# A change to a kernel

A Trainium2 kernel in Tile. Each change is traced through the code before it is run; then its result is given, and at the end why.

## The inputs

From the reference program:

~~~python
D_MODEL = 1024
BATCH = 1
SEQ = 256
DEPTH = 2
GRID_W = 64
CTX_LEN = 256
N_MIXERS = 2
N_A = (DEPTH + 1) // 2
N_B = DEPTH // 2
N_MOD = 9
D_FF = 2816
CONV_DIM = D_MODEL
CONV_W = 3
MLA_HEADS = 8
QK_NOPE = 128
QK_ROPE = 64
QK_HEAD = QK_NOPE + QK_ROPE
V_HEAD = 128
Q_LORA = 256
KV_LORA = 128
ROPE_BASE = 10000.0
QK_SCALE = QK_HEAD ** -0.5
Q_BLOCK = 128
EPS = 1e-6
kernel_name = "hybrid_shortconv_mla_macaron_dit"
_drawn_inputs = setup_inputs
def setup_inputs(seed: int = 0) -> dict:
    key = jax.random.key(seed)
    ks = jax.random.split(key, 24)
    f32 = jnp.float32
    def nrm(k, shape, scale):
        return jax.random.normal(k, shape, f32) * scale
    def gain(k, shape):
        return 1.0 + 0.1 * jax.random.normal(k, shape, f32)
    D = D_MODEL
    return {
        "x": nrm(ks[0], (BATCH, SEQ, D), 1.0),
        "c": nrm(ks[1], (BATCH, D), 1.0),
        "ctx": nrm(ks[2], (BATCH, CTX_LEN, D), 1.0),
        "c_ctx": nrm(ks[3], (D,), 1.0),
        "w_mod": nrm(ks[4], (DEPTH, D, N_MOD * D), 0.5 * D ** -0.5),
        "b_mod": nrm(ks[5], (DEPTH, N_MOD * D), 0.02),
        "g_norm": gain(ks[6], (DEPTH, 3, D)),
        "ffn_w1": nrm(ks[7], (DEPTH, 2, D, D_FF), D ** -0.5),
        "ffn_w3": nrm(ks[8], (DEPTH, 2, D, D_FF), D ** -0.5),
        "ffn_w2": nrm(ks[9], (DEPTH, 2, D_FF, D), D_FF ** -0.5),
        "sc_w_in": nrm(ks[10], (N_A, D, 3 * CONV_DIM), D ** -0.5),
        "sc_conv": nrm(ks[11], (N_A, CONV_W, CONV_DIM), CONV_W ** -0.5),
        "sc_w_out": nrm(ks[12], (N_A, CONV_DIM, D), CONV_DIM ** -0.5),
        "mla_w_a": nrm(ks[13], (N_B, D, Q_LORA + KV_LORA + QK_ROPE), D ** -0.5),
        "mla_g_qa": gain(ks[14], (N_B, Q_LORA)),
        "mla_w_uq": nrm(ks[15], (N_B, Q_LORA, MLA_HEADS * QK_HEAD), Q_LORA ** -0.5),
        "mla_g_kva": gain(ks[16], (N_B, KV_LORA)),
        "mla_w_ukv": nrm(ks[17], (N_B, KV_LORA, MLA_HEADS * (QK_NOPE + V_HEAD)), KV_LORA ** -0.5),
        "mla_g_q": gain(ks[18], (N_B, QK_HEAD)),
        "mla_g_k": gain(ks[19], (N_B, QK_HEAD)),
        "mla_w_o": nrm(ks[20], (N_B, MLA_HEADS * V_HEAD, D), (MLA_HEADS * V_HEAD) ** -0.5),
    }
def setup_inputs(seed=0):
    import zlib
    import numpy as np
    out = dict(_drawn_inputs(seed))
    spreads = {}
    factors = {'ctx': 3.897, 'mla_g_qa': 8.0, 'mla_g_kva': 8.0, 'mla_g_q': 8.0, 'mla_g_k': 8.0}
    for name, (base, spread) in spreads.items():
        noise = np.random.default_rng([zlib.crc32(name.encode()), seed]).standard_normal(out[name].shape)
        drawn = base * np.exp(spread * noise) if base else spread * noise
        out[name] = __import__('jax').numpy.asarray(drawn.astype(out[name].dtype))
    for name, factor in factors.items():
        out[name] = (out[name] * factor).astype(out[name].dtype)
    return out
~~~

## The kernel

This version passes the check below. Parts that the changes do not touch are left out, as marked.

~~~python
# ... lines 1 to 4 stand in the diff
from concourse import mybir
from concourse._compat import with_exitstack
F32 = mybir.dt.float32
F32R = mybir.dt.float32r
AF = mybir.ActivationFunctionType
ALU = mybir.AluOpType
AX = mybir.AxisListType
P = 128
D = 1024
ND = D // P
NLAT = 256
NCTX = 256
T = NLAT + NCTX
DEPTH = 2
NMOD = 9
DFF = 2816
NF = DFF // P
PARTS = ((0, 7), (7, 14), (14, 22))
GMAX = 8
HEADS = 8
QK_NOPE = 128
QK_ROPE = 64
QK_HEAD = QK_NOPE + QK_ROPE
V_HEAD = 128
Q_LORA = 256
# ... lines 30 to 36 stand in the diff
GRID_W = 64
ROPE_BASE = 10000.0
LAT = (0, NLAT)
CTX = (NLAT, T)
ALL = (0, T)
V_BMOD = 0
V_GN = V_BMOD + DEPTH * NMOD * ND
V_CONV = V_GN + DEPTH * 3 * ND
V_GQA = V_CONV + 3 * ND
V_GKVA = V_GQA + 2
V_GQN = V_GKVA + 1
V_GKN = V_GQN + 1
V_GQR = V_GKN + 1
V_GKR = V_GQR + 64
V_N = V_GKR + 64
NB = 3
RAWB = 2
MODB = 4
EARLY = ("gh", "gl", None, "gh")
NROW = 16
CP = 32
MOD_US = 8.0
WCOLS = 16 * P
NZ = NLAT + 2
ZCUT = 3
class Kern:
    def __init__(self, ctx, tc, a, out):
        self.ctx, self.tc, self.nc, self.a, self.out = ctx, tc, tc.nc, a, out
        pool = lambda name, bufs=1, **k: ctx.enter_context(tc.tile_pool(name=name, bufs=bufs, **k))
        self.const = pool("const")
        self.big = pool("big")
        self.wp = pool("wp", NB)
        self.rawp = pool("rawp", RAWB)
        self.tmp = pool("tmp", 2)
        self.psum = pool("psum", 8, space=bass.MemoryType.PSUM)
        self.n = 0
# ... lines 73 to 78 stand in the diff
        a = self.a
        u = []
        def ffn(l, s):
            for i, (f0, f1) in enumerate(PARTS):
                for f in range(f0, f1):
                    u.append((a["w13"][l, s, f], 16 * P))
                for d in range(ND // 2):
                    u.append((a[f"w2_{i}"][l, s, d], 2 * (f1 - f0) * P))
        ffn(0, 0)
        for ch in range(ND):
            u.append((a["cin_cu"][ch], 16 * P))
            u.append((a["cin_b"][ch], 8 * P))
        for i in range(ND // 2):
            u.append((a["cout"][i], 16 * P))
        ffn(0, 1)
        ffn(1, 0)
        u.append((a["waq"], ND * Q_LORA))
        u.append((a["wak"], ND * KR_N))
        for i in range(2):
            u.append((a["wuq"][i], HEADS * QK_HEAD))
        u.append((a["wukv"], 16 * P))
        for i in range(ND // 2):
            u.append((a["wo"][i], 16 * P))
        ffn(1, 1)
        self.units = u
        self.raw = {}
        self.ready = {}
# ... lines 106 to 116 stand in the diff
        return [self.wp.tile([P, WCOLS], F32R, tag=t, name=self.nm(t)) for t in ("wh", "wl")]
    def conv_unit(self, j, fine=False):
        if j >= len(self.units):
            return
        n = self.units[j][1]
        self.dma_to(j + 1)
        raw = self.raw.pop(j)
        h, l = self.wslot()
        step = n // (4 if fine else 2) // P * P
        for b0 in range(0, n, step):
            b1 = min(b0 + step, n)
            self.nc.scalar.copy(h[:, b0:b1], raw[:, b0:b1])
            self.nc.vector.tensor_tensor(
                l[:, b0:b1], raw[:, b0:b1], h[:, b0:b1].bitcast(F32), ALU.subtract
            )
        self.ready[j] = (h, l)
        if not self.hold:
            self.dma_to(j + 1 + RAWB)
    def take(self):
        i = self.pos
        self.pos += 1
        return (i,) + self.ready.pop(i)
    def done(self, u, fine=False):
        self.conv_unit(u[0] + NB, fine)
    def mm3(self, ps, c, u, b, x, k, start, stop):
        _, wh, wl = u
        xh, xl = x
        o = ps[:, c[0]:c[1]]
        b = slice(b * P, (b + 1) * P)
        mm = self.nc.tensor.matmul
        mm(o, wh[:, b], xh[:, k, c[0]:c[1]], start=start, stop=False)
        mm(o, wl[:, b], xh[:, k, c[0]:c[1]], start=False, stop=False)
        mm(o, wh[:, b], xl[:, k, c[0]:c[1]], start=False, stop=stop)
    def group(self, ps, c, u, b0, x, ks):
        for n, k in enumerate(ks):
            self.mm3(ps, c, u, b0 + k, x, k, n == 0, n == len(ks) - 1)
    def split(self, src, h, l, scale=None):
        if scale is None:
            self.nc.scalar.copy(h, src)
            self.nc.vector.tensor_tensor(l, src, h.bitcast(F32), ALU.subtract)
        else:
            self.nc.scalar.activation(h, src, AF.Copy, scale=scale)
            self.nc.vector.scalar_tensor_tensor(l, src, scale, h.bitcast(F32), ALU.mult, ALU.subtract)
    def mod_setup(self):
# ... lines 161 to 164 left out
        for l in range(DEPTH):
            for js in ((0, 1), (2,), (3, 4), (5,), (6, 7), (8,)):
                for c in range(ND):
                    for j in js:
                        self.mod_order.append((l, j, c))
# ... lines 170 to 173 left out
    def mod_dma_to(self, j):
        while self.mod_dma < min(j, len(self.mod_order)):
            i = self.mod_dma
            if i < 16 and EARLY[i // 4]:
                if i % 4 == 0:
                    self.early = self.big.tile([P, 4, D], F32, tag=EARLY[i // 4], name=self.nm("early"))
                t = self.early[:, i % 4, :]
            else:
                t = self.gp.tile([P, D], F32, tag="wm", name=self.nm("wm"), bufs=MODB)
            self.nc.sync.dma_start(t, self.a["wmod"][i])
            self.mod_tiles[i] = t
            self.mod_dma += 1
    def mod_step(self):
        if self.mod_pos >= len(self.mod_order):
            return
        nc = self.nc
        i = self.mod_pos
        self.mod_pos += 1
        l, j, c = self.mod_order[i]
        m = j * ND + c
        b = self.vec[:, V_BMOD + l * NMOD * ND + m:V_BMOD + l * NMOD * ND + m + 1]
        self.mod_dma_to(i + 1)
        w = self.mod_tiles.pop(i)
        for cond in range(2):
            o = self.mod[:, l, m, cond:cond + 1]
            junk = self.gp.tile([P, D], F32, tag="junk", name=self.nm("junk"), bufs=1)
            ins = nc.vector.tensor_tensor_reduce(
                junk, w, self.crow[:, cond, :], 1.0, 0.0, ALU.mult, ALU.add, o
            )
            self.tc.keep_in_program_order(ins)
        if not self.hold:
            self.mod_dma_to(i + 1 + MODB)
        src, dst = self.mod[:, l, m, :], self.fin[:, l, m, :]
        if j in (1, 4, 7):
            g = V_GN + (l * 3 + j // 3) * ND + c
            nc.vector.tensor_scalar(dst, src, b, 1.0, ALU.add, ALU.add)
            nc.vector.tensor_scalar(dst, dst, self.vec[:, g:g + 1], None, ALU.mult)
        elif j in (2, 8):
            nc.vector.tensor_scalar(dst, src, b, 0.5, ALU.add, ALU.mult)
        else:
            nc.vector.tensor_scalar(dst, src, b, None, ALU.add)
    def mod_rows(self, g):
        nc = self.nc
        ws = [self.mod_tiles.pop(4 * g + q) for q in range(4)]
        pr = self.mmps()
        for k in range(ND):
            for q, w in enumerate(ws):
# ... lines 221 to 232 stand in the diff
            nc.vector.tensor_tensor(dst, src[:, :, j, 0:2], v(V_BMOD + m), ALU.add)
            if j:
                nc.vector.scalar_tensor_tensor(dst, dst, 1.0, v(V_GN + 2 * g), ALU.add, ALU.mult)
    def mod_need(self, l, js):
        need = max(i for i, (a, j, c) in enumerate(self.mod_order) if a == l and j in js)
        while self.mod_pos <= need:
            self.mod_step()
    def f(self, l, j, c, cond):
        return self.fin[:, l, j * ND + c, cond:cond + 1]
    def bg(self, us, quiet=False):
        self.credit += us
        n = 0
        while self.credit >= MOD_US and not quiet and n < 3:
            self.credit -= MOD_US
            self.mod_step()
            n += 1
    def rsqrt(self, ss, n, w, out):
        nc = self.nc
        y = self.tmp.tile([P, T], F32, tag="t0", name=self.nm("ry"))
        m = self.tmp.tile([P, T], F32, tag="t1", name=self.nm("rm"))
        nc.scalar.activation(y[:, :w], ss, AF.Ln, bias=self.eps, scale=1.0 / n)
        nc.scalar.activation(y[:, :w], y[:, :w], AF.Exp, scale=-0.5)
        nc.vector.tensor_scalar(m[:, :w], ss, -0.5 / n, -0.5 * EPS, ALU.mult, ALU.add)
        q = self.tmp.tile([P, T], F32, tag="t2", name=self.nm("rq"), bufs=1)
        nc.vector.tensor_tensor(q[:, :w], y[:, :w], y[:, :w], ALU.mult)
        nc.vector.tensor_tensor(q[:, :w], q[:, :w], m[:, :w], ALU.mult)
        nc.vector.scalar_tensor_tensor(out, q[:, :w], 1.5, y[:, :w], ALU.add, ALU.mult)
    def square_acc(self, d, c):
        nc = self.nc
        sq = self.tmp.tile([P, T], F32, tag="sq", name=self.nm("sq"))
# ... lines 263 to 265 left out
        if d == 0:
            nc.gpsimd.tensor_copy(self.acc[:, c[0]:c[1]], sq[:, c[0]:c[1]])
        else:
            nc.gpsimd.tensor_tensor(
                self.acc[:, c[0]:c[1]], self.acc[:, c[0]:c[1]], sq[:, c[0]:c[1]], ALU.add
            )
        return sq
    def norm_stats(self, c, sq):
        nc = self.nc
        ss = self.mmps()
        o = ss[:, c[0]:c[1]]
        nc.tensor.matmul(o, self.ones, self.acc[:, c[0]:c[1]], start=True, stop=False)
        nc.tensor.matmul(o, self.ones, sq[:, c[0]:c[1]], start=False, stop=True)
        return ss
    def norm_apply(self, ss, c, l, j0, cond):
        w = c[1] - c[0]
        r = self.tmp.tile([P, T], F32, tag="rstd", name=self.nm("rstd"))
        self.rsqrt(ss[:, c[0]:c[1]], D, w, r[:, :w])
        for k in range(ND):
            self.norm_chunk(r[:, :w], c, l, j0, cond, k)
        return r[:, :w]
    def norm_chunk(self, r, c, l, j0, cond, k, t=None):
        nc = self.nc
        w = c[1] - c[0]
        if t is None:
            t = self.tmp.tile([P, T], F32, tag="t0", name=self.nm("nt"))[:, :w]
            nc.vector.tensor_tensor(t, self.h[:, k, c[0]:c[1]], r, ALU.mult)
        u = self.tmp.tile([P, T], F32, tag="t1", name=self.nm("nu"))[:, :w]
        sh, a = self.f(l, j0, k, cond), self.f(l, j0 + 1, k, cond)
        yh, yl = self.yh[:, k, c[0]:c[1]], self.yl[:, k, c[0]:c[1]]
        nc.scalar.activation(yh, t, AF.Identity, bias=sh, scale=a)
        nc.vector.tensor_scalar(u, t, a, sh, ALU.mult, ALU.add)
        nc.vector.tensor_tensor(yl, u, yh.bitcast(F32), ALU.subtract)
    def new_y(self):
        self.yh = self.big.tile([P, ND, T], F32R, tag="yh", name=self.nm("yh"))
        self.yl = self.big.tile([P, ND, T], F32R, tag="yl", name=self.nm("yl"))
        self.y = (self.yh, self.yl)
# ... lines 303 to 306 left out
    def residual(self, ps, d, c, l, j):
        for cond, r in ((0, LAT), (1, CTX)):
            lo, hi = max(c[0], r[0]), min(c[1], r[1])
            if lo < hi:
                hh = self.h[:, d, lo:hi]
                self.nc.vector.scalar_tensor_tensor(
                    hh, ps[:, lo:hi], self.f(l, j, d, cond), hh, ALU.mult, ALU.add
                )
    def out_pair(self, u, x, ks, l, j, nxt, ctx_on):
        nk = len(ks)
        ds = (ND - 2, ND - 1)
        for e, d in enumerate(ds):
            ps = self.mmps()
            self.group(ps, LAT, u, e * nk, x, ks)
            self.residual(ps, d, LAT, l, j)
            sq = self.square_acc(d, LAT)
        self.new_y()
        cps = [self.mmps(), self.mmps()] if ctx_on else []
        steps = [(e, n) for e in range(len(cps)) for n in range(nk)]
        cut = 3 * nk // 4
        for e, n in steps[:cut]:
            self.mm3(cps[e], CTX, u, e * nk + ks[n], x, ks[n], n == 0, n == nk - 1)
        ss = self.norm_stats(LAT, sq)
        for e, n in steps[cut:]:
            self.mm3(cps[e], CTX, u, e * nk + ks[n], x, ks[n], n == 0, n == nk - 1)
        self.tc.keep_in_program_order(
            self.nc.scalar.preload_act_table_set("natural_log_exp_and_others"))
        self.norm_apply(ss, LAT, nxt[0], nxt[1], 0)
        self.pending = None
        if ctx_on:
            for e, d in enumerate(ds):
                self.residual(cps[e], d, CTX, l, j)
                sq2 = self.square_acc(d, CTX)
            self.pending = lambda: self.norm_apply(self.norm_stats(CTX, sq2), CTX, nxt[0], nxt[1], 1)
    def in_first(self, lat, ctx):
        for k in range(ND):
            for f in lat:
                f(k)
            if k == 1 and self.pending is not None:
# ... lines 346 to 350 left out
    def by_k(self, c, ps, u, b0):
        return lambda k: self.mm3(ps, c, u, b0 + k, self.y, k, k == 0, k == ND - 1)
    def ffn_epi(self, p1, p3, g, f, w):
        nc = self.nc
        gh, gl = g
        s = self.tmp.tile([P, T], F32, tag="t3", name=self.nm("s"))
        nc.scalar.activation(s[:, :w], p1[:, :w], AF.Silu)
        nc.vector.tensor_tensor(s[:, :w], p3[:, :w], s[:, :w], ALU.mult)
        self.split(s[:, :w], gh[:, f, :w], gl[:, f, :w])
    def first_early(self, un, pss, g, l, j0):
        nc = self.nc
        def mms(ks):
            for k in ks:
                for u, pp in zip(un, pss):
                    for p, b in zip(pp, (0, ND)):
                        self.mm3(p, (0, NZ), u, b + k, self.z, k, k == 0, k == ND - 1)
        mms(range(ZCUT))
        ss = self.norm_stats(LAT, self.z_sq)
        self.tc.keep_in_program_order(
            nc.scalar.preload_act_table_set("natural_log_exp_and_others"))
        mms(range(ZCUT, ND))
        self.new_y()
        r = self.norm_apply(ss, LAT, l, j0, 0)
        for f, (p1, p3) in enumerate(pss):
            b = self.tmp.tile([P, 2], F32, tag="zb", name=self.nm("zb"))
            s = self.tmp.tile([P, T], F32, tag="t3", name=self.nm("zs"))[:, :NLAT]
            t = self.tmp.tile([P, T], F32, tag="sq", name=self.nm("zt"))[:, :NLAT]
            for i, p in enumerate((p1, p3)):
                nc.vector.tensor_copy(b[:, i:i + 1], p[:, NLAT:NLAT + 1])
            nc.vector.tensor_tensor(s, p1[:, :NLAT], r, ALU.mult)
            nc.scalar.activation(s, s, AF.Silu, bias=b[:, 0:1])
            nc.vector.tensor_tensor(t, p3[:, :NLAT], r, ALU.mult)
            nc.vector.scalar_tensor_tensor(s, t, b[:, 1:2], s, ALU.add, ALU.mult)
            self.split(s, g[0][:, f, :NLAT], g[1][:, f, :NLAT])
    def ffn(self, l, s, ctx_on, nxt, start=None, late=False):
        c = ALL if ctx_on else LAT
        w = c[1]
        us = w * 3 * ND / 2.37e3
        jg = 2 if s == 0 else 8
        for part, (f0, f1) in enumerate(PARTS):
            g = self.new_g()
            nf = f1 - f0
            first = 0
            if part == 0:
                first = 3 if start is not None else 2
                un, pss = [], []
                def more(n):
# ... lines 398 to 411 stand in the diff
                    if nxt is not None:
                        self.ffn_epi(p1, p3, g, f, w)
                    self.done(u)
            for f in range(first, nf):
                u = self.take()
                p1, p3 = self.mmps(), self.mmps()
                self.group(p1, c, u, 0, self.y, range(ND))
                self.group(p3, c, u, ND, self.y, range(ND))
                self.ffn_epi(p1, p3, g, f, w)
                self.done(u)
                self.bg(2 * us)
            self.mod_need(l, (jg,))
            end = part == len(PARTS) - 1
            ks = list(range(nf))
            held = []
            for i in range(ND // 2):
                u = self.take()
                if end and i == 0 and nxt is not None:
                    self.mod_need(*nxt[2])
                if end and late and i >= ND // 2 - 2:
                    for e in range(2):
                        ps = self.mmps()
                        self.group(ps, LAT, u, e * nf, g, ks)
                        self.residual(ps, 2 * i + e, LAT, l, jg)
                        sq = self.square_acc(2 * i + e, LAT)
                    held.append(u)
                    self.late = held, g, ks, jg, sq
                    continue
                if end and i == ND // 2 - 1 and nxt is not None:
# ... lines 441 to 443 left out
                for e in range(2):
                    d = 2 * i + e
                    ps = self.mmps()
                    self.group(ps, c, u, e * nf, g, ks)
                    self.residual(ps, d, c, l, jg)
                    if end:
                        if nxt is not None:
# ... lines 451 to 453 left out
                near = end and nxt is not None and i > 0
                self.done(u, near)
                self.bg(2 * us * nf / ND, near)
    def conv_epi(self, pc, pu, pb, z, ch):
        nc = self.nc
        cs = self.tmp.tile([P, T], F32, tag="t3", name=self.nm("cs"))
        cu = self.tmp.tile([P, T], F32, tag="t0", name=self.nm("cu"))
        o = self.tmp.tile([P, T], F32, tag="t1", name=self.nm("co"))
        nc.scalar.copy(cs, pc)
        nc.vector.tensor_tensor(cu, pu, cs, ALU.mult)
        w = lambda i: self.vec[:, V_CONV + i * ND + ch:V_CONV + i * ND + ch + 1]
        nc.scalar.activation(o, cu, AF.Copy, scale=w(1))
# ... lines 466 to 468 left out
        nc.vector.scalar_tensor_tensor(
            o3[:, :, 1:n], c3[:, :, 0:n - 1], w(0), o3[:, :, 1:n], ALU.mult, ALU.add
        )
        nc.vector.scalar_tensor_tensor(
            o3[:, :, 0:n - 1], c3[:, :, 1:n], w(2), o3[:, :, 0:n - 1], ALU.mult, ALU.add
        )
        nc.vector.tensor_tensor(o, pb, o, ALU.mult)
        self.split(o, z[0][:, ch, :], z[1][:, ch, :])
    def conv(self, l, nxt):
        z = self.new_g()
        for ch in range(ND):
            if ch != 1:
                ucu, ps = self.take(), [self.mmps() for _ in range(2)]
            else:
                ucu, ps = nxt_cu
            ub = self.take()
            ps.append(self.mmps())
            wb = ((ucu, 0), (ucu, ND), (ub, 0))
            if ch == 0:
                self.in_first([self.by_k(LAT, p, *w) for p, w in zip(ps, wb)], [])
                nxt_cu = self.take(), [self.mmps() for _ in range(2)]
                for p, b in zip(nxt_cu[1], (0, ND)):
                    self.group(p, LAT, nxt_cu[0], b, self.y, range(ND))
                self.in_first([], [self.by_k(CTX, p, *w) for p, w in zip(ps, wb)])
            else:
                for p, (u, b) in zip(ps, wb):
                    c = CTX if ch == 1 and u is ucu else ALL
                    self.group(p, c, u, b, self.y, range(ND))
            self.conv_epi(*ps, z, ch)
# ... lines 498 to 502 left out
        for i in range(ND // 2):
# ... lines 504 to 508 left out
            else:
                for e in range(2):
                    d = 2 * i + e
                    ps = self.mmps()
                    self.group(ps, ALL, u, e * ND, z, range(ND))
                    self.residual(ps, d, ALL, l, 5)
                    self.square_acc(d, ALL)
                self.bg(10.4, i > 0)
            self.done(u, i > 0)
    def rot(self, src, tt, tabs, out, nh):
        nc = self.nc
        n = nh * QK_ROPE
        z = self.tmp.tile([P, T], F32, tag="t3", name=self.nm("rz"))[:, :n]
        hv = lambda x: x.rearrange("p (h r) -> p h r", h=nh)
        tb = lambda t: t[:, tt:tt + 1, :].broadcast_to([P, nh, QK_ROPE])
        nc.vector.tensor_tensor(hv(out), hv(src), tb(tabs[0]), ALU.mult)
        nc.vector.tensor_tensor(hv(z), hv(src), tb(tabs[1]), ALU.mult)
        v4 = lambda x: x.rearrange("p (g e f) -> p g e f", e=2, f=QK_ROPE // 4)
        for e in range(2):
            o = v4(out)[:, :, e, :]
            nc.gpsimd.tensor_tensor(o, o, v4(z)[:, :, 1 - e, :], ALU.add)
    def tiny_rsqrt(self, ss, n, cols, mp):
# ... lines 531 to 533 left out
        nc.scalar.activation(y, ss, AF.Ln, bias=self.eps, scale=1.0 / n)
        nc.scalar.activation(y, y, AF.Exp, scale=-0.5)
# ... lines 536 to 540 left out
    def sumsq(self, src, nh, w, out, scale=1.0):
        nc = self.nc
        for i in range(nh):
            j = self.tmp.tile([P, T], F32, tag="t2", name=self.nm("sj"), bufs=1)
# ... lines 545 to 558 left out
    def mla(self, l, nxt, mp):
# ... lines 560 to 578 left out
        held, g, ks, jg, sq = self.late
        nk = len(ks)
        d0 = ND - 2 * len(held)
        cps = {}
# ... lines 583 to 603 left out
        ss = self.norm_stats(LAT, sq)
# ... lines 605 to 607 left out
        pc = [self.mmps() for _ in range(2)]
# ... lines 609 to 631 left out
            t = self.tmp.tile([P, T], F32, tag="t0", name=self.nm("ta"))
# ... lines 633 to 664 left out
        ss = self.norm_stats(CTX, sqs[ND - 1])
# ... lines 666 to 692 left out
        def q_norm(tt):
# ... lines 694 to 696 left out
            src = []
            for piece in range(2):
                t = self.tmp.tile([P, T], F32, tag="t1", name=self.nm("tn"))
# ... lines 700 to 705 left out
            t = self.tmp.tile([P, T], F32, tag="t0", name=self.nm("tr"))
# ... lines 707 to 722 left out
            t = self.tmp.tile([P, T], F32, tag="t0", name=self.nm("nt"))[:, :NCTX]
# ... lines 724 to 764 left out
        kv, src = [], {}
        def step(op, *n):
# ... lines 767 to 793 left out
            elif op == "H":
# ... lines 795 to 799 left out
        kts, pts, ps = {}, {}, {}
        def keys(j):
            kts[j] = kt = self.wslot()
            for i in range(3):
                tp = self.mmps()
                for tt in range(4):
                    if i < 2:
                        src = kn[:, tt, (2 * j + i) * P:(2 * j + i + 1) * P]
                    else:
                        src = self.h[:, 2 * tt + j // 2, NLAT + (j % 2) * P:NLAT + (j % 2 + 1) * P]
                    nc.tensor.transpose(tp[:, tt * P:(tt + 1) * P], src, self.ident)
                s = slice(i * T, (i + 1) * T)
                self.split(tp, kt[0][:, s], kt[1][:, s])
        def scores(i):
# ... lines 814 to 816 left out
            sl = slice(e * hp, (e + 1) * hp)
            ns = slice(e * T, (e + 1) * T)
            rs = slice(2 * T, 3 * T)
            qs = slice(qb * P, (qb + 1) * P)
            S = self.mmps()
            qn = [t[:, hd, qs] for t in q]
            qp = [t[sl, j, qs] for t in qr]
            mm(S, qn[0], kt[0][:, ns], start=True, stop=False)
            mm(S, qn[0], kt[1][:, ns], start=False, stop=False)
            mm(S, qn[1], kt[0][:, ns], start=False, stop=False)
            mm(S, qp[0], kt[0][sl, rs], start=False, stop=False)
            mm(S, qp[0], kt[1][sl, rs], start=False, stop=False)
            mm(S, qp[1], kt[0][sl, rs], start=False, stop=True)
            ps[i] = p = self.tmp.tile([P, T], F32, tag=("t0", "t1")[qb], name=self.nm("p"))
            st = small(4, "st")
            nc.vector.tensor_reduce(st[:, 0:1], S, AX.X, ALU.max, negate=True)
            nc.scalar.activation(p, S, AF.Exp, bias=st[:, 0:1], accum_out=st[:, 1:2])
            nc.vector.reciprocal(st[:, 2:3], st[:, 1:2])
            nc.vector.tensor_scalar(p, p, st[:, 2:3], None, ALU.mult)
        def probs(i):
            hd, qb = i // 2, i % 2
            j, e = hd // 2, hd % 2
            if i % 4 == 0:
                pts[j] = self.wslot()
            p = ps.pop(i)
            tp = self.mmps()
            for t in range(4):
                nc.tensor.transpose(tp[:, t * P:(t + 1) * P], p[:, t * P:(t + 1) * P], self.ident)
            qs = slice(qb * P, (qb + 1) * P)
            pv = [x[:, e * 4 * NLAT:(e + 1) * 4 * NLAT].rearrange("p (k t) -> p k t", k=4) for x in pts[j]]
            self.split(tp.rearrange("p (k t) -> p k t", k=4), pv[0][:, :, qs], pv[1][:, :, qs])
        def values(hd):
            j, e = hd // 2, hd % 2
            pv = [x[:, e * 4 * NLAT:(e + 1) * 4 * NLAT].rearrange("p (k t) -> p k t", k=4) for x in pts[j]]
            o = self.mmps()[:, :NLAT]
            vs = slice(hd * P, (hd + 1) * P)
# ... lines 853 to 856 left out
            self.split(o, ot[0][:, hd, :], ot[1][:, hd, :])
        for op in MLA_ORDER.split():
            step(op[0], *(int(x) for x in op[1:]))
        n = 2 * HEADS
        for i in range(n):
# ... lines 862 to 867 left out
            if i == n - 1:
                u = self.take()
                po = [self.mmps() for _ in range(2)]
                for e, p in enumerate(po):
                    for k in range(4):
                        self.mm3(p, LAT, u, e * ND + k, ot, k, k == 0, False)
            probs(i)
            if i == n - 5:
                first = kv[0][0] + 1
                self.conv_unit(first)
        values(HEADS - 1)
        for i in range(1, NB):
            self.conv_unit(first + i)
# ... lines 881 to 883 left out
        self.split(self.fin[:, l, js * ND:(js + 1) * ND, :], zh[:, :, NLAT:], zl[:, :, NLAT:])
        for i in range(ND // 2):
            if i:
                u = self.take()
            for e in range(2):
                d = 2 * i + e
                if i:
                    p = self.mmps()
                    self.group(p, LAT, u, e * ND, ot, range(ND))
                else:
                    p = po[e]
                    for k in range(4, ND):
                        self.mm3(p, LAT, u, e * ND + k, ot, k, False, k == ND - 1)
                self.residual(p, d, LAT, l, 5)
                self.split(self.h[:, d, :NLAT], zh[:, d, :NLAT], zl[:, d, :NLAT], self.f(l, ja, d, 0))
                self.z_sq = self.square_acc(d, LAT)
            self.done(u, i > 1)
    def build(self):
        nc, a = self.nc, self.a
        self.plan()
        self.cT = self.const.tile([P, ND, 2], F32, name="cT")
        self.vec = self.const.tile([P, V_N], F32, name="vec")
        self.cst = self.const.tile([P, P + 4 * QK_ROPE], F32, name="cst")
        self.ones = self.const.tile([P, P], F32, name="ones")
        self.eps = self.const.tile([P, 1], F32, name="eps")
        self.acc = self.const.tile([P, T], F32, name="acc")
        self.h = self.big.tile([P, ND, T], F32, tag="h", name="h")
# ... lines 911 to 929 stand in the diff
            self.cTp = gp.tile([P, ND, CP], F32, name="cTp")
# ... lines 931 to 937 stand in the diff
                if d == 0:
# ... lines 939 to 993 stand in the diff
            self.ffn(0, 1, True, (1, 0, (1, (0, 1))))
            self.ffn(1, 0, True, (1, 3, (1, (3, 4))), late=True)
            self.mod_need(1, (8,))
        with self.tc.tile_pool(name="mp", bufs=1) as mp:
            self.mla(1, (1, 6, (1, (6, 7))), mp)
            self.ffn(1, 1, False, None)
@with_exitstack
def tile_backbone(ctx: ExitStack, tc: tile.TileContext, a: dict, out: bass.AP):
    Kern(ctx, tc, a, out).build()
def _by_rows(l, j, c):
    return l == 0 and j < 2
def _tables():
    nf = QK_ROPE // 4
    t = np.arange(NLAT)
    pos = np.stack([t // GRID_W, t % GRID_W]).astype(np.float32)
    inv = (np.float32(ROPE_BASE) ** (-np.arange(nf, dtype=np.float32) / np.float32(nf))).astype(np.float32)
    cos = np.zeros((NLAT, QK_ROPE), np.float32)
# ... lines 1011 to 1020 left out
def layout(x, c, ctx, c_ctx, w_mod, b_mod, g_norm, ffn_w1, ffn_w3, ffn_w2,
           sc_w_in, sc_conv, sc_w_out, mla_w_a, mla_g_qa, mla_w_uq, mla_g_kva,
           mla_w_ukv, mla_g_q, mla_g_k, mla_w_o):
    C = np.ascontiguousarray
    o = {}
    o["hT"] = C(np.concatenate([x[0], ctx[0]], 0).T.reshape(ND, P, T).transpose(1, 0, 2))
    o["cc"] = C(np.concatenate([c[0], c_ctx])[None])
    o["cT"] = C(np.stack([c[0], c_ctx], 1).reshape(ND, P, 2).transpose(1, 0, 2))
    wn = w_mod.reshape(DEPTH, ND, P, NMOD, ND, P).transpose(0, 3, 4, 2, 1, 5)
    wm = w_mod.transpose(0, 2, 1).reshape(DEPTH, NMOD, ND, P, D)
    parts = []
    for l in range(DEPTH):
        for js in ((0, 1), (2,), (3, 4), (5,), (6, 7), (8,)):
            for ch in range(ND):
                for j in js:
                    nat = _by_rows(l, j, ch)
                    parts.append(wn[l, j, ch].reshape(P, D) if nat else wm[l, j, ch])
    o["wmod"] = np.stack(parts)
    w13 = np.stack([ffn_w1, ffn_w3], 2).reshape(DEPTH, 2, 2, ND, P, NF, P)
    o["w13"] = C(w13.transpose(0, 1, 5, 4, 2, 3, 6).reshape(DEPTH, 2, NF, P, 2 * ND * P))
    for i, (f0, f1) in enumerate(PARTS):
        w2 = ffn_w2[:, :, f0 * P:f1 * P].reshape(DEPTH, 2, f1 - f0, P, ND // 2, 2, P)
        o[f"w2_{i}"] = C(w2.transpose(0, 1, 4, 3, 5, 2, 6).reshape(DEPTH, 2, ND // 2, P, -1))
    ci = sc_w_in[0].reshape(ND, P, 3, ND, P)
    o["cin_cu"] = C(ci[:, :, 1:3].transpose(3, 1, 2, 0, 4).reshape(ND, P, 2 * ND * P))
    o["cin_b"] = C(ci[:, :, 0].transpose(2, 1, 0, 3).reshape(ND, P, ND * P))
    blocks = lambda w: w.reshape(ND, P, ND // 2, 2, P).transpose(2, 1, 3, 0, 4).reshape(ND // 2, P, 2 * ND * P)
    o["cout"] = C(blocks(sc_w_out[0]))
    o["wo"] = C(blocks(mla_w_o[0]))
    wa = mla_w_a[0].reshape(ND, P, Q_LORA + KR_N).transpose(1, 0, 2)
    o["waq"] = C(wa[:, :, :Q_LORA].reshape(P, ND * Q_LORA))
    o["wak"] = C(wa[:, :, Q_LORA:].reshape(P, ND * KR_N))
    uq = mla_w_uq[0].reshape(2, P, HEADS, QK_HEAD)
    o["wuq"] = C(np.concatenate(
        [uq[..., :QK_NOPE].reshape(2, P, -1), uq[..., QK_NOPE:].reshape(2, P, -1)], 2))
    ukv = mla_w_ukv[0].reshape(KV_LORA, HEADS, 2, P)
    o["wukv"] = C(ukv.transpose(0, 2, 1, 3).reshape(P, 16 * P))
# ... lines 1058 to 1060 left out
    o["vec"] = C(np.concatenate([
# ... lines 1062 to 1064 left out
    o["cst"] = C(_tables())
    return o
def kernel(**inputs):
    import concourse.bacc as _bacc
    from concourse.bass_utils import run_bass_kernel_spmd as _run
# ... lines 1070 to 1080 left out
    return np.ascontiguousarray(got.reshape(D, NLAT).T)[None]
~~~

## The check

Each version is built for the chip and then run in the instruction-level simulator with its race detector on. The run must end, and the outputs must be finite and agree with the reference within bounds. A version can fail by a data race, a semaphore race, a deadlock, NaN or inf, wrong values, a read of memory that it has not written, or a refusal by the build. The simulator fills memory that was never written with NaN and refuses most reads of bytes that still belong to an earlier tile. Tile gives a tile its slot at its first write; tiles of one tag take their slots in the order in which the code first writes them, while other ready work may be reordered; a deadlock over slots is found when the kernel is built. The race detector takes semaphore waits and drains, with what follows from them, as order. Queue order serves between TensorE's matmuls and transposes, except in the row-tile case below; on another engine it does not order a compute instruction's write after an earlier compute instruction's read, whatever the distance. It also counts as data races, when nothing orders them, two engines on one PSUM bank and 32-partition quadrant, reads included; two matmuls from different row tiles of one tiling mode into one bank and quadrant; and two Pool instructions in which different Q7 cores both read or both write the same 16 partitions, the cores being counted from each operand's start partition. A wait on an engine's compute instruction covers its earlier compute instructions. Most reads of SBUF or PSUM bytes last written under another tensor's name are refused, padding included.

## Change 1, to the kernel above

~~~diff
--- before.py
+++ after.py
@@ -1,4 +1,4 @@
-from contextlib import ExitStack
+from contextlib import ExitStack, contextmanager
 import numpy as np
 import concourse.bass as bass
 import concourse.tile as tile
@@ -30,7 +30,13 @@
 KV_LORA = 128
 QK_SCALE = QK_HEAD ** -0.5
 KR_N = KV_LORA + QK_ROPE
-FIRST_ORDER = """G0 U C0 C1 U S A0 A1 U T G1 C2 B0 B1 C3 A2 A3 B2 B3 G2 C4 A4 B4 C5 A5 B5 G3 Z C6 A6 B6 C7 A7 B7"""
+FIRST_ORDER = """
+g0 h00 r0 x0 h02 l00 f0 l02 Y0 U0 A00
+n1 a1 y1 h10 h12 l10 l12 A01 U1 A10 h01 h03 l01 l03 A11 n2 n3
+g1 r1 x1 h20 h22 U2 f1 a2 l20 l22 y2 A20 A21 a3 y3 n4 A02 A12 A22
+g2 r2 x2 f2 h11 h13 l11 l13 n5 a4 y4 A03 A13 A23 a5 y5 h21 h23 l21 l23 A04 A14 A24
+g3 r3 x3 f3 n6 a6 y6 n7 a7 y7 A05 A15 A25 m m Z A06 A07 A16 A17 A26 A27
+"""
 MLA_ORDER = """L0 Q01 Q00 Q02 L1 R N0 n0 n1 T1 Q12 T0 Q10 n2 n3 Q11 N1 X1 n4 n5 D0 n6 n7 D1 D2 D3 D4 D5 D6 O0 D7 U K00 L2 L3 K10 T2 T3 V0 X3 K20 K30 O1 V1 V2 V3 H K31 K21 K11 K01"""
 FILL = (5, 14, 1, 6, 0)
 EPS = 1e-6
@@ -73,6 +79,21 @@
     def nm(self, s):
         self.n += 1
         return f"{s}_{self.n}"
+    @contextmanager
+    def in_order(self):
+        traced = self.nc.cur_bb.bb.instructions
+        last = traced[-1]
+        yield
+        traced = self.nc.cur_bb.bb.instructions
+        at = next(k for k in reversed(range(len(traced))) if traced[k] is last) + 1
+        prev = {}
+        for i in traced[at:]:
+            if i.engine in prev:
+                self.tc.add_manual_dep(
+                    i, prev[i.engine],
+                    mybir.DependencyInfo(mybir.DependencyClass.NoSync, mybir.DependencyReason.DATA),
+                    reason="in_order")
+            prev[i.engine] = i.name
     def mmps(self):
         return self.psum.tile([P, T], F32, tag="mm", name=self.nm("mm"))
     def plan(self):
@@ -106,11 +127,17 @@
         self.pos = 0
         self.dma_pos = 0
         self.hold = True
-    def dma_to(self, j):
+    def dma_to(self, j, halves=False):
         while self.dma_pos < min(j, len(self.units)):
             ap, n = self.units[self.dma_pos]
             t = self.rawp.tile([P, WCOLS], F32, tag="raw", name=self.nm("raw"))
-            self.nc.sync.dma_start(t[:, :n], ap)
+            if halves:
+                d, s = [x.rearrange("p (e n) -> p e n", e=2) for x in (t[:, :n], ap)]
+                for i in range(2):
+                    b = slice(i * n // 4, (i + 1) * n // 4)
+                    self.nc.sync.dma_start(d[:, :, b], s[:, :, b])
+            else:
+                self.nc.sync.dma_start(t[:, :n], ap)
             self.raw[self.dma_pos] = t
             self.dma_pos += 1
     def wslot(self):
@@ -221,12 +248,19 @@
                 nc.tensor.matmul(
                     pr[q * CP:(q + 1) * CP, 0:P], self.cTp[:, k, :], w[:, k * P:(k + 1) * P],
                     start=k == 0, stop=k == ND - 1, tile_position=(0, q * CP))
-        row = self.tmp.tile([P, T], F32, tag="t2", name=self.nm("row"), bufs=1)[:, 0:P]
-        nc.scalar.copy(row, pr[:, 0:P])
+        self.mrow = pr
+    def mod_copy(self):
+        row = self.gp.tile([P, P], F32, tag="row", name=self.nm("row"), bufs=1)
+        self.nc.scalar.copy(row, self.mrow[:, 0:P])
+        self.mrow = row
+    def mod_turn(self):
         pc = self.mmps()
-        nc.tensor.transpose(pc[:, 0:P], row, self.ident)
-        src = pc[:, 0:P].rearrange("p (c j x) -> p c j x", c=2, j=2)
-        for j in range(2):
+        self.nc.tensor.transpose(pc[:, 0:P], self.mrow, self.ident)
+        self.mrow = pc
+    def mod_fin(self, g):
+        nc = self.nc
+        src = self.mrow[:, 0:P].rearrange("p (c j x) -> p c j x", c=2, j=2)
+        for j in (1, 0):
             m = j * ND + 2 * g
             v = lambda o: self.vec[:, o:o + 2].unsqueeze(2).broadcast_to([P, 2, 2])
             dst = self.fin[:, 0, m:m + 2, :]
@@ -398,14 +432,15 @@
                     for _ in range(n):
                         un.append(self.take())
                         pss.append((self.mmps(), self.mmps()))
-                more(2)
+                if start is None:
+                    more(2)
                 mk = lambda cc: [
                     self.by_k(cc, p, u, b) for u, pp in zip(un, pss) for p, b in zip(pp, (0, ND))
                 ]
                 if nxt is None:
                     self.first_early(un, pss, g, l, 6)
                 elif start is not None:
-                    start(lambda: mk(ALL), more)
+                    start(un, pss, more)
                 else:
                     self.in_first(mk(LAT), mk(CTX) if ctx_on else [])
                 for f, (u, (p1, p3)) in enumerate(zip(un, pss)):
@@ -911,19 +946,22 @@
         self.ident = self.cst[:, 0:P]
         self.cos = self.cst[:, P:P + 2 * QK_ROPE].rearrange("p (t r) -> p t r", t=2)
         self.sin = self.cst[:, P + 2 * QK_ROPE:].rearrange("p (t r) -> p t r", t=2)
-        cvec = self.rawp.tile([P, WCOLS], F32, tag="raw", name="cvec")
-        nc.sync.dma_start(cvec[0:1, :], a["cc"])
-        nc.sync.dma_start(self.cT, a["cT"])
-        nc.sync.dma_start(self.cst, a["cst"])
-        nc.sync.dma_start(self.vec, a["vec"])
         nc.gpsimd.memset(self.ones, 1.0)
         nc.gpsimd.memset(self.eps, EPS)
         with self.tc.tile_pool(name="gp", bufs=1) as gp:
             self.gp = gp
             self.mod_setup()
-            for i in range(4):
-                nc.sync.dma_start(self.h[:, 2 * i:2 * i + 2, :], a["hT"][:, 2 * i:2 * i + 2, :])
+            first = self.in_order()
+            first.__enter__()
+            cvec = self.rawp.tile([P, WCOLS], F32, tag="raw", name="cvec")
+            nc.sync.dma_start(self.cT, a["cT"])
+            nc.sync.dma_start(cvec[0:1, :], a["cc"])
+            for d in range(ND):
+                nc.sync.dma_start(self.h[:, d, :], a["hT"][:, d, :])
             self.mod_dma_to(4)
+            nc.sync.dma_start(self.vec, a["vec"])
+            nc.sync.dma_start(self.cst, a["cst"])
+            self.dma_to(1, True)
             self.dma_to(2)
             self.mod_dma_to(8)
             self.crow = gp.tile([P, 2, D], F32, name="crow")
@@ -931,7 +969,16 @@
             nc.vector.memset(self.cTp, 0.0)
             nc.scalar.activation(self.cTp[:, :, 0:2], self.cT, AF.Silu)
             self.new_y()
-            ss = self.mmps()
+            cf = self.crow.rearrange("p a b -> p (a b)")
+            cps = []
+            for i in range(4):
+                ps = self.mmps()
+                nc.tensor.matmul(ps, self.ones[0:1, :], cvec[0:1, i * 512:(i + 1) * 512], start=True, stop=True)
+                cps.append(ps)
+            def crow(i):
+                nc.scalar.activation(cf[:, i * 512:(i + 1) * 512], cps[i], AF.Silu)
+            crow(0)
+            crow(1)
             for d in range(ND):
                 sq = self.tmp.tile([P, T], F32, tag="sq", name=self.nm("sq"))
                 nc.scalar.activation(sq, self.h[:, d, :], AF.Square)
@@ -939,55 +986,97 @@
                     sq0 = sq
                 else:
                     nc.vector.tensor_tensor(self.acc, sq0 if d == 1 else self.acc, sq, ALU.add)
-            cf = self.crow.rearrange("p a b -> p (a b)")
-            for i in range(4):
-                ps = self.mmps()
-                nc.tensor.matmul(ps, self.ones[0:1, :], cvec[0:1, i * 512:(i + 1) * 512], start=True, stop=True)
-                nc.scalar.activation(cf[:, i * 512:(i + 1) * 512], ps, AF.Silu)
-            nc.tensor.matmul(ss, self.ones, self.acc, start=True, stop=True)
-            self.tc.keep_in_program_order(
-                nc.scalar.preload_act_table_set("natural_log_exp_and_others"))
+            ss = self.mmps()
             r = self.tmp.tile([P, T], F32, tag="rstd", name=self.nm("rstd"))
-            self.rsqrt(ss, D, T, r)
-            def chunk(k):
-                t = self.tmp.tile([P, T], F32, tag="t0", name=self.nm("nt"))
-                u = self.tmp.tile([P, T], F32, tag="t1", name=self.nm("nu"))
-                (nc.gpsimd if k else nc.vector).tensor_tensor(t, self.h[:, k, :], r, ALU.mult)
-                for cond, c in ((0, LAT), (1, CTX)):
+            ry, rm = [self.tmp.tile([P, T], F32, tag=t, name=self.nm("r")) for t in ("t0", "t1")]
+            rq = self.tmp.tile([P, T], F32, tag="t2", name=self.nm("rq"), bufs=1)
+            nc.scalar.preload_act_table_set("natural_log_exp_and_others")
+            halves = [slice(*c) for c in (LAT, CTX)]
+            for c in halves:
+                nc.tensor.matmul(ss[:, c], self.ones, self.acc[:, c], start=True, stop=True)
+            for c in halves:
+                nc.scalar.activation(ry[:, c], ss[:, c], AF.Ln, bias=self.eps, scale=1.0 / D)
+                nc.scalar.activation(ry[:, c], ry[:, c], AF.Exp, scale=-0.5)
+            nc.scalar.preload_act_table_set("silu_and_others")
+            crow(2)
+            crow(3)
+            nts = {}
+            nts[0] = self.tmp.tile([P, T], F32, tag="t0", name=self.nm("nt"))
+            for c in halves:
+                nc.vector.tensor_scalar(rm[:, c], ss[:, c], -0.5 / D, -0.5 * EPS, ALU.mult, ALU.add)
+                nc.vector.tensor_tensor(rq[:, c], ry[:, c], ry[:, c], ALU.mult)
+                nc.vector.tensor_tensor(rq[:, c], rq[:, c], rm[:, c], ALU.mult)
+                nc.vector.scalar_tensor_tensor(r[:, c], rq[:, c], 1.5, ry[:, c], ALU.add, ALU.mult)
+            for c in halves:
+                nc.vector.tensor_tensor(nts[0][:, c], self.h[:, 0, c], r[:, c], ALU.mult)
+            nus = {}
+            def nt(k):
+                nts[k] = self.tmp.tile([P, T], F32, tag="t0", name=self.nm("nt"))
+                nc.vector.tensor_tensor(nts[k], self.h[:, k, :], r, ALU.mult)
+            def nu(k):
+                u = nus[k] = self.tmp.tile([P, T], F32, tag="t1", name=self.nm("nu"))
+                for cond, c in enumerate(halves):
                     nc.scalar.activation(
-                        u[:, c[0]:c[1]], t[:, c[0]:c[1]], AF.Identity,
+                        u[:, c], nts[k][:, c], AF.Identity,
                         bias=self.f(0, 0, k, cond), scale=self.f(0, 1, k, cond))
-                self.split(u, self.yh[:, k, :], self.yl[:, k, :])
+                nc.scalar.copy(self.yh[:, k, :], u)
+            def yl(k):
+                nc.vector.tensor_tensor(self.yl[:, k, :], nus[k], self.yh[:, k, :].bitcast(F32), ALU.subtract)
             order = FIRST_ORDER.split()
-            units = [0]
-            def unit():
-                self.conv_unit(units[0], True)
-                units[0] += 1
-            def run(ops, groups=None, more=None):
+            raws = {}
+            def piece(op, j, p):
+                b = slice(p * 512, (p + 1) * 512)
+                if j not in raws:
+                    self.dma_to(j + 1)
+                    raws[j] = self.raw.pop(j), self.wslot()
+                    self.ready[j] = tuple(raws[j][1])
+                raw, (h, l) = raws[j]
+                if op == "h":
+                    nc.scalar.copy(h[:, b], raw[:, b])
+                else:
+                    nc.vector.tensor_tensor(l[:, b], raw[:, b], h[:, b].bitcast(F32), ALU.subtract)
+            def run(ops, un=None, pss=None, more=None):
                 for op in ops:
-                    k = int(op[1:] or 0)
-                    if op[0] == "G":
-                        if k < 2:
-                            self.dma_to(k + 3)
-                            self.mod_dma_to(4 * k + 12)
+                    k = int(op[1:2] or 0)
+                    k2 = int(op[2:3] or 0)
+                    o = op[0]
+                    if o == "g":
                         self.mod_rows(k)
-                    elif op[0] == "U":
-                        unit()
-                    elif op[0] == "C":
-                        chunk(k)
-                    elif op[0] == "A":
-                        for f in groups()[:4]:
-                            f(k)
-                    elif op[0] == "T":
+                        if k == 0:
+                            self.dma_to(3)
+                            self.mod_dma_to(16)
+                    elif o == "r":
+                        self.mod_copy()
+                    elif o == "x":
+                        self.mod_turn()
+                    elif o == "f":
+                        self.mod_fin(k)
+                    elif o == "m":
+                        self.mod_step()
+                    elif o in "hl":
+                        piece(o, k, k2)
+                    elif o == "n":
+                        nt(k)
+                    elif o == "a":
+                        nu(k)
+                    elif o == "y":
+                        yl(k)
+                    elif o == "Y":
+                        for cond, c in ((0, LAT), (1, CTX)):
+                            self.norm_chunk(r[:, c[0]:c[1]], c, 0, 0, cond, 0, nts[0][:, c[0]:c[1]])
+                    elif o == "U":
                         more(1)
-                    elif op[0] == "B":
-                        for f in groups()[4:]:
-                            f(k)
-                    elif op[0] == "Z":
+                    elif o == "A":
+                        for c in (LAT, CTX) if k2 == 0 and k == 0 else (ALL,):
+                            for p, b in zip(pss[k], (0, ND)):
+                                self.mm3(p, c, un[k], b + k2, self.y, k2, k2 == 0 and c != CTX, k2 == ND - 1)
+                    elif o == "Z":
                         self.hold = False
-            cut = order.index("S")
+            cut = next(i for i, o in enumerate(order) if o[0] == "U")
             run(order[:cut])
-            start = lambda groups, more: run(order[cut + 1:], groups, more)
+            def start(un, pss, more):
+                run(order[cut:], un, pss, more)
+                first.__exit__(None, None, None)
             self.pending = None
             self.ffn(0, 0, True, (0, 3, (0, (3, 4))), start)
             self.conv(0, (0, 6, (0, (6, 7))))
~~~

### Trace

1. The hunks, in order.
- Import of `contextmanager`. `FIRST_ORDER` becomes a finer op list.
- `in_order` adds NoSync edges per engine.
- `dma_to(halves)` splits one load into two DMAs on tag "raw".
- `mod_rows` is cut into `mod_copy`, `mod_turn` and `mod_fin`; the row tile moves from tmp "t2" to `gp` "row".
- `ffn` calls `start(un, pss, more)` and skips `more(2)`.
- The prologue reorders its DMAs, moves the cvec matmuls up, handles `ss` in halves, uses nt/nu/yl for "t0"/"t1", and lets A ops write the "mm" banks.

2. Space. `row` adds 128*4 = 512 bytes per partition.
- Printed tiles: const about 7904 if mod and fin sit there; big 5*16384 = 81920; wp 6*8192 = 49152; rawp 16384; tmp 5*4096+2048+64 = 22592; gp 8192+1024+16384+4096+512 = 30208.
- The sum is 208160 against about 212,800 (about 208 KiB). It fits by about 4,650 bytes, with some left-out allocations unseen.

3. Does the edge of `in_order` point the right way? `add_manual_dep(i, prev[i.engine], ...)` makes the later instruction depend on the earlier name on the same engine. This is the same form as a NoSync edge to an earlier instruction. Each engine's order then equals code order, so every edge runs backward in the trace. The context opens after the memsets, so `traced[-1]` exists. It closes through `first.__exit__(None, None, None)` at the end of `start`, where the generator ends normally.

4. With strict order, can the sync queue block on something behind it?
- Its order is cT, cc, eight hT, mod 0-3 (tag gh), vec, cst, unit 0 (two DMAs), unit 1, mod 4-7 (gl). After g0 come unit 2, mod 8-11 (wm), mod 12-15 (gh again), then mod 16 and 17 from "m m".
- "raw" has 2 slots. cvec and unit 0 fill them; unit 1 waits for the four cvec matmuls, which need only `ones` and cc.
- Unit 2 waits for unit 0's last reader, `l03`, in the second row. Everything before `l03` needs mods 0-3, vec, cst and units 0 and 1, all earlier on the queue. g1 needs mod 4-7, also earlier.
- g2 needs mod 8-11 behind unit 2, and g2 comes after `l03`. mod 12-15 needs g0's matmuls only.
- mod 16 needs a wm slot freed by g2. No cycle.

5. Do the half DMAs cover what is read? n = 2048, so d is [P, 2, 1024]; i=0 gives b = 0:512, i=1 gives 512:1024. DMA 0 fills columns 0-511 and 1024-1535, DMA 1 the rest. All 2048 columns are written, under the same tile.

6. Weight pieces against A ops. Piece p is columns 512p to 512p+511. `A0k` reads blocks k and 8+k, so k 0-3 needs pieces 0 and 2, and k 4-7 needs pieces 1 and 3.
- Unit 0: h00 h02 l00 l02 precede A00; h01 h03 l01 l03 precede A04.
- Unit 1: h10 h12 l10 l12 precede U1 and A10; h11 h13 l11 l13 precede A14.
- Unit 2: h20 h22 l20 l22 precede A20; h21 h23 l21 l23 precede A24.
- `self.ready[j]` is set at the first piece, before each U, so `take` finds 0, 1, 2. The wp tags have three slots for three units. Each (unit, k) pair occurs once: A0, A1 and A2 each run 0 to 7.

7. Activations. y0 precedes A00, y1 A01, y2 A20, y3 A03, y4 and y5 their A ops, and y6 and y7 the last ones. `fin`: f0 writes chunks 0 and 1 before Y0 and a1; f1 precedes a2, f2 precedes a4, f3 precedes a6. `mod_fin` keeps the indices and only swaps j, whose outputs are disjoint.

8. Slots of "t0" (two): ry, nt0, n1, n2, and so on.
- n1 needs ry done, which the rstd product settles earlier on DVE. n2 needs Y0's reads. n3 needs a1, listed earlier.
- n4 needs a2 (earlier in that row), n5 needs a3, n6 needs a4, n7 needs a5: all earlier.
- "t1": rm, two from Y0, then u1 to u7. u_k needs y_(k-2), or Y0's subtraction for a1 and a2. a3 follows y1, a5 follows y3 and a7 follows y5.
- "t2" now holds only rq here. "row" has one slot: r1 waits for x0, listed before it.

9. PSUM count. cps takes four, ss one, then pr0, pc0, and two per unit, six of which stay live. From A20 on, two banks remain for pr and pc. cps are drained by crow(0..3) and ss by the Ln and `rm` reads, all before run. pr2 and pc2 use the two free banks, and pr3 needs pr2 read by r2, pc3 needs pc2 read by f2. Slots come from a free pool, so the six live banks do not block a turn.

10. Is `start` False on the CTX half of A00 a read of stale PSUM? For unit 0, k2=0 the loop does LAT with start True, then CTX with `c != CTX` False. The Trainium skill's PSUM page says a starting matmul clears the has_written bits of the whole 2 KiB bank over the quadrants written. M is 128, so all four are covered. The first CTX matmul therefore overwrites; its second and third add. A01 then adds over ALL on set bits. Had CTX started True, LAT's bits would have been cleared. A10 and A20 start over ALL at once. Values are right.

11. The two `ss` matmuls both start in one bank. The second clears bits, not data, and LAT's group is already complete. Both precede any read in code. ACT and DVE reads of that bank are serialised by Tile's bank tracking, so no bank conflict follows. In `pr` the four column tiles write 32 partitions each, so the copy of 128 partitions reads written bytes.

12. Operand rules. `mod_copy` is ACT from PSUM to SBUF. `mod_fin` and the `rm` op have one PSUM input each. No Pool op touches PSUM; the `nt` products moved to DVE. yh is written by ACT as F32R, as before.

13. Tables. crow(2) and crow(3) use Silu after `preload_act_table_set("silu_and_others")`. The Trainium skill does not list that name; ScalarE's page says loads are placed before activations that need them, so a wrong preload costs time rather than values. Whether the builder accepts the name is the one unseen point. The crow halves 2 and 3 are written before "m m" reads `self.crow`. The start of `mod_pos` stands in left-out lines.

14. After `start`, `done(u)` calls conv_unit(3) to conv_unit(5). `dma_pos` is 3, and raw slots free from units 1 and 2 whose pieces are all traced. `hold` is False by then. The g tile on tag gh is first written after early 12-15, whose reader g3 is earlier on PE.

15. Weighing. No traced path yields a cycle, an unwritten read or wrong accumulation. The riskiest new access is the CTX matmul without start, closed by `k2 == 0 and c != CTX` with LAT first in the same bank. Leftover risk lies in builder internals behind `in_order` and the table name. The forecast is a pass.

Verdict before the run: it passes the check (chance of passing: 80 in 100).

### Result

The version passed the check.

## Why change 1 passed

A near version deadlocked:

~~~text
DeadlockException: Deadlock detected!
Tile raw_26_213 (needed by I-214, InstDMACopy from kernel.py::140) is waiting for a slot of tag 'raw' of pool 'rawp' (bufs=2); all of that tag's slots are held by raw_2_105, raw_3_108.
If the tiles on a line above must be live at the same time, raise bufs= for their tag or give some of them another tag.
  line 1166, in kernel: with tile.TileContext(nc) as tc:
~~~

From that version to this one:

~~~diff
--- before.py
+++ after.py
@@ -33,6 +33,6 @@
 FIRST_ORDER = """
 g0 h00 r0 x0 h02 l00 f0 l02 Y0 U0 A00
-n1 a1 y1 h10 h12 l10 l12 A01 n2 n3 U1 A10 A11
-g1 r1 x1 h20 h22 U2 f1 a2 l20 l22 y2 A20 A21 a3 y3 h01 h03 l01 l03 n4 A02 A12 A22
+n1 a1 y1 h10 h12 l10 l12 A01 U1 A10 h01 h03 l01 l03 A11 n2 n3
+g1 r1 x1 h20 h22 U2 f1 a2 l20 l22 y2 A20 A21 a3 y3 n4 A02 A12 A22
 g2 r2 x2 f2 h11 h13 l11 l13 n5 a4 y4 A03 A13 A23 a5 y5 h21 h23 l21 l23 A04 A14 A24
 g3 r3 x3 f3 n6 a6 y6 n7 a7 y7 A05 A15 A25 m m Z A06 A07 A16 A17 A26 A27
@@ -1070,5 +1070,5 @@
                         for c in (LAT, CTX) if k2 == 0 and k == 0 else (ALL,):
                             for p, b in zip(pss[k], (0, ND)):
-                                self.mm3(p, c, un[k], b + k2, self.y, k2, k2 == 0, k2 == ND - 1)
+                                self.mm3(p, c, un[k], b + k2, self.y, k2, k2 == 0 and c != CTX, k2 == ND - 1)
                     elif o == "Z":
                         self.hold = False
~~~

The easiest place to break is the two-slot tag "raw". Its load for unit 2, issued by `self.dma_to(3)` after g0, needs a slot that unit 0 or unit 1 holds; unit 0's comes free first, once h01, h03, l01 and l03 have run. `in_order` chains each engine in code order, so on each engine these must precede the pieces that read unit 2. Here `A10 h01 h03 l01 l03 A11` comes before `h20 h22`.

In the near version `h20 h22` came first and `h01 h03 l01 l03` after `y3`. On ScalarE h20 needed unit 2's load, the load needed a slot of unit 0 or unit 1, and h01 and h03, like unit 1's h11 and h13, were chained behind h20. The message fits: counted through the printed `nm` calls, numbers 2, 3 and 26 go to the raw tiles of units 0, 1 and 2, so unit 2 (raw_26_213) waits while units 0 and 1 (raw_2_105 and raw_3_108) hold both slots. The rule comes from the message (slots) and the code (the order edges).

The other differing line, `k2 == 0 and c != CTX`, was not run alone. By the Trainium skill's PSUM page, a starting CTX matmul clears the whole bank's bits, so A01's first matmul would overwrite LAT's k=0 sum. The passing line lets CTX overwrite on bits LAT's start already cleared.

The trace in hindsight. The forecast was right. Step 4 decided it: unit 2's load waits for `l03`, and everything before `l03` needs only loads queued earlier. Step 10 closed the accumulation risk on the PSUM page's rule. Step 7 sets y2 against the wrong reader: A20 reads chunk 0, and chunk 2 is first read by A02, which also comes after y2, so its conclusion stands. The recounts hold: 208160 bytes and about 4,650 spare for the printed tiles, pieces 0 and 2 for k 0 to 3, six live banks from A20. The result settles three doubts: the left-out allocations fit, the builder accepts "silu_and_others", and the `in_order` edges build. Step 2 left unseen allocations open, step 13 rested on the unseen table name and on left-out lines for `mod_pos`, and step 3 took the edge's direction from the argument order. A simulator pass leaves the chip's timing open.

To carry over. When a change pins each engine to code order and splits the reads of a tile into pieces, check that the last reader of a slot comes, on every engine, before the first reader of the tile that waits for that slot. When one PSUM bank is filled in column halves, check that only the first half's first matmul starts if both halves accumulate later.
